# A change to a kernel

A Trainium2 kernel in Tile. Each change is traced through the code before it is run; then its result is given, and at the end why.

## The inputs

From the reference program:

~~~python
D_MODEL = 1024
BATCH = 1
SEQ = 2048
DEPTH = 1
PLE_DIM = 256
MIX_WIDTH = D_MODEL
GDN_WIDTH = MIX_WIDTH // 2
HGRN_WIDTH = MIX_WIDTH - GDN_WIDTH
HEAD_DIM = 128
GDN_HEADS = GDN_WIDTH // HEAD_DIM
HGRN_HEADS = HGRN_WIDTH // HEAD_DIM
CONV_WIDTH = 4
GDN_CHUNK = 64
HGRN_CHUNK = 16
D_FF = 4 * D_MODEL
EPS = 1e-6
OFF_GDN_QKV = 0
OFF_GDN_Z = OFF_GDN_QKV + 3 * GDN_WIDTH
OFF_GDN_A = OFF_GDN_Z + GDN_WIDTH
OFF_GDN_B = OFF_GDN_A + GDN_HEADS
OFF_HG_F = OFF_GDN_B + GDN_HEADS
OFF_HG_I = OFF_HG_F + HGRN_WIDTH
OFF_HG_Q = OFF_HG_I + HGRN_WIDTH
OFF_HG_G = OFF_HG_Q + HGRN_WIDTH
IN_COLS = OFF_HG_G + HGRN_WIDTH
kernel_name = 'hymba_gdn_hgrn2_sandwich_ple'
_drawn_inputs = setup_inputs
def setup_inputs(seed: int = 0) -> dict:
    key = jax.random.key(seed)
    ks = jax.random.split(key, 20)
    f32 = jnp.float32
    nrm = lambda k, shape, scale: scale * jax.random.normal(k, shape, f32)
    gain = lambda k, shape: 1.0 + 0.02 * jax.random.normal(k, shape, f32)
    return {
        'x': jax.random.normal(ks[0], (BATCH, SEQ, D_MODEL), f32),
        'p': jax.random.normal(ks[1], (DEPTH, BATCH, SEQ, PLE_DIM), f32),
        'pre_mix_norm': gain(ks[2], (DEPTH, D_MODEL)),
        'w_in': nrm(ks[3], (DEPTH, D_MODEL, IN_COLS), D_MODEL ** -0.5),
        'gdn_conv': nrm(ks[4], (DEPTH, CONV_WIDTH, 3 * GDN_WIDTH), CONV_WIDTH ** -0.5),
        'gdn_a_log': jnp.log(jax.random.uniform(ks[5], (DEPTH, GDN_HEADS), f32, 1.0, 16.0)),
        'gdn_dt_bias': nrm(ks[6], (DEPTH, GDN_HEADS), 0.1),
        'gdn_norm': gain(ks[7], (DEPTH, HEAD_DIM)),
        'hgrn_lb_logits': nrm(ks[8], (DEPTH, HGRN_WIDTH), 1.0),
        'hgrn_norm': gain(ks[9], (DEPTH, HEAD_DIM)),
        'w_out': nrm(ks[10], (DEPTH, MIX_WIDTH, D_MODEL), MIX_WIDTH ** -0.5),
        'post_mix_norm': gain(ks[11], (DEPTH, D_MODEL)),
        'pre_mlp_norm': gain(ks[12], (DEPTH, D_MODEL)),
        'w_mlp_up': nrm(ks[13], (DEPTH, D_MODEL, D_FF), D_MODEL ** -0.5),
        'w_mlp_down': nrm(ks[14], (DEPTH, D_FF, D_MODEL), D_FF ** -0.5),
        'post_mlp_norm': gain(ks[15], (DEPTH, D_MODEL)),
        'w_ple_proj': nrm(ks[16], (DEPTH, PLE_DIM, D_MODEL), PLE_DIM ** -0.5),
        'ple_norm': gain(ks[17], (DEPTH, D_MODEL)),
        'w_ple_gate': nrm(ks[18], (DEPTH, D_MODEL, D_MODEL), D_MODEL ** -0.5),
    }
def setup_inputs(seed=0):
    import zlib
    import numpy as np
    out = dict(_drawn_inputs(seed))
    spreads = {}
    factors = {'gdn_a_log': 4.188,
     'gdn_dt_bias': 8.0,
     'gdn_norm': 21.2,
     'hgrn_norm': 15.867,
     'post_mix_norm': 10.544,
     'pre_mlp_norm': 14.339,
     'post_mlp_norm': 18.501,
     'ple_norm': 36.394}
    for name, (base, spread) in spreads.items():
        noise = np.random.default_rng([zlib.crc32(name.encode()), seed]).standard_normal(out[name].shape)
        drawn = base * np.exp(spread * noise) if base else spread * noise
        out[name] = __import__('jax').numpy.asarray(drawn.astype(out[name].dtype))
    for name, factor in factors.items():
        out[name] = (out[name] * factor).astype(out[name].dtype)
    return out
~~~

## The kernel

This version passes the check below. Parts that the changes do not touch are left out, as marked.

~~~python
from contextlib import ExitStack
from functools import partial
import numpy as np
import concourse.bass as bass
import concourse.tile as tile
from concourse import mybir
from concourse._compat import with_exitstack
F32 = mybir.dt.float32
F32R = mybir.dt.float32r
BF16 = mybir.dt.bfloat16
U32 = mybir.dt.uint32
AF = mybir.ActivationFunctionType
ALU = mybir.AluOpType
AX = mybir.AxisListType
PSUM = bass.MemoryType.PSUM
DRAM = bass.MemoryType.DRAM
P = 128
T = 2048
D = 1024
KD = D // P
QT = 512
NQ = T // QT
NC = QT // P
FF = 4096
PLE = 256
EPS = 1e-6
LEVELS = (1, 2, 4, 8, 16, 32, 64)
SB = 32
NB = P // SB
GR = P // (NC * NB)
GC = SB // GR
R_PREMIX, R_POSTMIX, R_PREMLP, R_POSTMLP, R_PLE = 0, 8, 16, 24, 32
R_GNORM, R_HNORM, R_LB, R_CONV = 40, 41, 42, 46
N_ROWS = R_CONV + 48
C_IDENT, C_NEG, C_UNIT, C_MASK = 0, 1, 3, 4
N_CONST = C_MASK + len(LEVELS)
OUT_STEPS = (1, 5) + tuple(range(7, 20)) + (20, 26)
MLP_STEPS = (1, 5) + tuple(range(7, 25, 2))
AMID_STEPS = (1, 5) + tuple(range(12, 39, 3))
A_STEPS = ((3, 6, 7, 8, 9, 10, 12, 14) + tuple(range(16, 24)) + (24, 26, 28, 30, 32, 34, 36)
           + tuple(o for c in range(38, 54, 4) for o in (c, c + 1.5, c + 2.5))
           + (53, 55, 57, 59, 60, 61, 63, 64))
I_STEPS = (22,)
B_STEPS = (24, 26, 28, 30, 32, 34, 36, 38, 40, 42, 44, 45, 46, 48, 50, 52, 53, 54, 56, 57)
A_AHEAD = (-8, -6)
A_FIRST = (3, 7, 8, 8, 9, 10, 12, 14) + tuple(range(16, 24)) + (24, 26, 29, 32, 34, 36, 37)
A_LAST = (A_STEPS[:16] + (24, 25, 27, 28, 29, 30, 31) + tuple(range(32, 44))
          + (44, 46, 48, 49, 50, 51, 53, 54))
B_LAST = tuple(range(24, 34)) + (35, 36, 37, 39, 41, 42, 43, 44, 46, 47)
LAST = 44
def constants():
# ... lines 52 to 57 left out
    c[:, C_UNIT] = (i % SB == GC * (j % GR) + i // SB)
    for n, s in enumerate(LEVELS):
        if s == 1:
            m = j // 2 == i % (P // 2)
# ... lines 62 to 66 left out
def trunk(ctx, tc, x, xT, pT, vecs, w_in, w_ab, gdn_a_log, gdn_dt_bias, w_out, w_up, w_down,
          w_ple, w_gate, consts, out):
    nc = tc.nc
    V, S, G, PE = nc.vector, nc.scalar, nc.gpsimd, nc.tensor
    cp = ctx.enter_context(tc.tile_pool(name="cp", bufs=1))
    ra = ctx.enter_context(tc.tile_pool(name="ra", bufs=10))
    wctx = ctx.enter_context(ExitStack())
    wp = wctx.enter_context(tc.tile_pool(name="wp", bufs=3, side="right"))
    st = ctx.enter_context(tc.tile_pool(name="st", bufs=2))
    sm = ctx.enter_context(tc.tile_pool(name="sm", bufs=3))
    dr = ctx.enter_context(tc.tile_pool(name="dr", bufs=1, space=DRAM))
    pm = ctx.enter_context(tc.tile_pool(name="pm", bufs=2, space=PSUM))
    pp = ctx.enter_context(tc.tile_pool(name="pp", bufs=4, space=PSUM))
    ph = pp
    po = ctx.enter_context(tc.tile_pool(name="po", bufs=2, space=PSUM))
    def bank(name, pool=None):
        return (pool or pm).tile([P, QT], F32, tag="ps", name=name)
    def blk(c):
        return slice(c * P, (c + 1) * P)
    mixers = ctx.enter_context(ExitStack())
    cm = mixers.enter_context(tc.tile_pool(name="cm", bufs=1))
    cst = cm.tile([P, N_CONST, P], F32, name="cst")
    rows = cp.tile([N_ROWS, P], F32, name="rows")
    dec = cp.tile([4, 2], F32, name="dec")
    ident = cst[:, C_IDENT, :]
    negm = cst[:, C_NEG : C_NEG + 2, :]
    unit = cst[:, C_UNIT, :].rearrange("p (g i) -> p g i", i=SB)
    mask = [cst[:, C_MASK + n, : P if n else P // 2] for n in range(len(LEVELS))]
    cols = cp.tile([P, N_ROWS], F32, name="cols")
    ple_w = cp.tile([P, KD], F32, name="ple_w")
    def col(r):
        return cols[:, r : r + 1]
    lg = cols[:, R_LB : R_LB + 4]
    bounds = cp.tile([P, 5, 4], F32, name="bounds")
    lb, lb1, ha, hna, hb = (bounds[:, i] for i in range(5))
    nexpa = cp.tile([4, 1], F32, name="nexpa")
    def vectors():
        ps = bank("ps_rows", pp)
# ... lines 105 to 117 left out
    mhalf = cp.tile([P, NC], F32, name="mhalf")
    V.memset(mhalf, -0.5)
    one = cm.tile([P, P], F32, name="one")
    ones = cp.tile([P, P], F32R, name="ones")
    V.memset(one, 1.0)
    V.tensor_copy(ones, one)
    def rsqrt(v):
        G.tensor_tensor(v, v, mhalf, ALU.pow)
    def split(t, eng, raw):
        S.activation(t[:, 0], raw, AF.Copy)
        eng.tensor_tensor(t[:, 1], raw, t[:, 0], ALU.subtract)
    def weights(name, src, k=KD):
        w = wp.tile([P, 2, k, P], F32R, tag="whl", name=f"w_{name}")
        raw = wp.tile([P, k, P], F32, tag="raw", name=f"raw_{name}", bufs=2)
        nc.sync.dma_start(raw, src)
        split(w, G, raw)
        return w
    cached, sumd = {}, {}
    def keep(key, w):
        c = dr.tile([P, 2 * KD * P], F32, name=f"cache_{key}")
        nc.sync.dma_start(c, w.bitcast(F32).rearrange("p h k n -> p (h k n)"))
        cached[key] = c
    def reload(key, name):
        w = wp.tile([P, 2, KD, P], F32R, tag="whl", name=f"w_{name}")
        nc.sync.dma_start(w.bitcast(F32).rearrange("p h k n -> p (h k n)"), cached[key])
        return w
    def gemm(ps, terms):
        n = len(terms)
        for i, (a, b) in enumerate(terms):
            PE.matmul(ps, a, b, start=i == 0, stop=i == n - 1)
    def project(ps, w, xt):
        terms = []
        for k, xk in enumerate(xt):
            terms += [(w[:, 0, k, :], xk[:, 0, :]), (w[:, 0, k, :], xk[:, 1, :]), (w[:, 1, k, :], xk[:, 0, :])]
        gemm(ps, terms)
    def operand(pool, src, name, scale=None, rsb=None, raw=None, stage=None):
        if raw is None:
            raw = stage.tile([P, QT], F32, tag="ld", name=f"raw_{name}", bufs=2)
            nc.sync.dma_start(raw, src)
        if scale is not None:
            V.scalar_tensor_tensor(raw, raw, scale, rsb, ALU.mult, ALU.mult)
        t = pool.tile([P, 2, QT], F32R, tag="ring", name=name)
        split(t, V, raw)
        return t
    def plain(t):
        return t[:, 1].bitcast(F32)
    def split_in_place(t):
        S.activation(t[:, 0], plain(t), AF.Copy)
        V.tensor_tensor(t[:, 1], plain(t), t[:, 0], ALU.subtract)
    pair, turns = [False], [0]
    def squares(acc, src, k, name, eng=V):
        if acc is None:
            acc = st.tile([P, QT], F32, tag="acc", name=f"acc_{name}", bufs=3)
            S.activation(acc, src, AF.Square)
        else:
            turns[0] += 1
            if pair[0] and turns[0] % 2:
                sq = st.tile([P, QT], F32, tag="late", name=f"sq_{name}_{k}")
            else:
                sq = st.tile([P, QT], F32, tag="sq", name=f"sq_{name}_{k}", bufs=1)
            S.activation(sq, src, AF.Square)
            eng.tensor_tensor(acc, acc, sq, ALU.add)
        return acc
    def spread(m, name):
        rd = dr.tile([1, QT], F32, name=f"rd_{name}")
        nc.sync.dma_start(rd.rearrange("o (p n) -> (o p) n", n=NC), m)
        return rd
    def spread_load(rd, name, pool=None, tag="rsb", bufs=2):
        rsb = (pool or st).tile([P, QT], F32, tag=tag, name=f"rsb_{name}", bufs=bufs)
        nc.sync.dma_start(rsb, rd.broadcast_to([P, QT]))
        return rsb
    def row_norm(acc, scale, eps, name):
        out = []
        for _ in norm_steps(acc, scale, eps, name, out.append):
            pass
        return out[0]
    def tok(q):
        return slice(q * QT, (q + 1) * QT)
    mixd = [[dr.tile([P, QT], F32, name=f"mixd{q}_{k}") for k in range(KD)] for q in range(NQ)]
    h1d = [[dr.tile([P, QT], F32, name=f"h1d{q}_{k}") for k in range(KD)] for q in range(NQ)]
    h2d = [[dr.tile([P, QT], F32, name=f"h2d{q}_{k}") for k in range(KD)] for q in range(NQ)]
    ed = [[dr.tile([P, QT], F32, name=f"ed{q}_{k}") for k in range(KD)] for q in range(NQ)]
    ple_r = [None] * NQ
    def norm_steps(acc, scale, eps, name, done, pool=None):
        hl = st.tile([P, 2, QT], F32R, tag="hl", name=f"hl_{name}", bufs=1)
        split(hl, V, acc)
        yield
        ps = bank(f"nrm_{name}", pool or pp)
        PE.matmul(ps, ones, hl[:, 0, :], start=True, stop=False)
        PE.matmul(ps, ones, hl[:, 1, :], start=False, stop=True)
        row = acc[0:1, :]
        S.activation(row, ps[0:1, :], AF.Copy)
        sd = dr.tile([1, QT], F32, name=f"sd_{name}")
        nc.sync.dma_start(sd, row)
        yield
        m = sm.tile([P, NC], F32, tag="m", name=f"m_{name}")
# ... lines 214 to 218 left out
        rd = dr.tile([1, QT], F32, name=f"rd_{name}")
        nc.sync.dma_start(rd.rearrange("o (p n) -> (o p) n", n=NC), m)
        done(rd)
    def stage_ple(i, name):
        raw = wp.tile([P, KD, P], F32, tag="raw", name=f"raw_{name}", bufs=2)
        nc.sync.dma_start(raw.rearrange("p (d k) n -> p d k n", k=2),
                          w_ple[4 * i : 4 * i + 4].rearrange("d p k n -> p d k n"))
        def ready(eng):
            w = wp.tile([P, 2, KD, P], F32R, tag="whl", name=f"w_{name}")
            for half in range(2):
                sl = slice(half * KD // 2, (half + 1) * KD // 2)
                split(w[:, :, sl], eng, raw[:, sl])
            return w
        return ready
    def embed_tile(q, d, w, pt, accs, pool, bufs):
        ps = bank(f"mme_{q}_{d}")
        project(ps, w[:, :, 2 * (d % 4) : 2 * (d % 4) + 2], pt)
        e = pool.tile([P, QT], F32, tag="ld", name=f"e{q}_{d}", bufs=bufs)
        S.activation(e, ps, AF.Copy)
        accs[q] = squares(accs[q], ps, d, f"e{q}")
        return lambda: nc.sync.dma_start(ed[q][d], e)
    ctx.enter_context(tc.manual_schedule(engines={mybir.EngineType.PE}))
    x_r, xts, accs = {}, {0: []}, {0: None, 1: None}
    turn, second = [0], []
    def next_pool():
        turn[0] += 1
        return ra if (turn[0] - 1) % 28 < 10 else second[0]
    xin = {}
    def mix_operands(q):
        xin[q] = []
        for k in range(KD):
            t = next_pool().tile([P, 2, QT], F32R, tag="ring", name=f"mixT{q}_{k}")
            nc.sync.dma_start(plain(t), mixd[q][k])
            split_in_place(t)
            xin[q].append(t)
            yield
    order = [(q, d) for q in range(NQ) for d in range(KD)]
    staged_out, ready, RAW = {}, {}, 3
    def stage_out(j):
        if j < len(order) and order[j][0] < RAW:
            raw = wp.tile([P, KD, P], F32, tag="raw", name=f"raw_out{j}", bufs=2)
            nc.sync.dma_start(raw, w_out[order[j][1]])
            staged_out[j] = raw
    def ready_out(j):
        if j >= len(order):
            return
        if j not in staged_out:
            ready[j] = reload(f"out{order[j][1]}", f"out{j}")
            return
        ready[j] = wp.tile([P, 2, KD, P], F32R, tag="whl", name=f"w_out{j}")
        split(ready[j], V, staged_out.pop(j))
        if order[j][0] == 0:
            keep(f"out{order[j][1]}", ready[j])
    clock, agenda = [0], {}
    def tick():
        for gen in agenda.pop(clock[0], ()):
            next(gen, None)
        clock[0] += 1
    def half():
        for gen in agenda.pop(clock[0] - 0.5, ()):
            next(gen, None)
    with ExitStack() as ectx:
        es = ectx.enter_context(tc.tile_pool(name="es", bufs=1))
        with tc.manual_schedule(engines={mybir.EngineType.SP, mybir.EngineType.Activation, mybir.EngineType.DVE}):
            ple0 = stage_ple(0, "plea0")
            praw = [es.tile([P, 2, QT], F32, name=f"praw{q}") for q in range(2)]
            nc.sync.dma_start(praw[0], pT[:, tok(0)].rearrange("(k p) t -> p k t", p=P))
            rows4 = x[tok(0), :].rearrange("(p c) d -> p c d", c=NC)
            xs = es.tile([P, NC, D], F32, name="xs")
            for c in range(0, NC, 2):
# ... lines 289 to 292 left out
            nc.sync.dma_start(dec[:, 1:2], gdn_dt_bias.rearrange("o h -> h o"))
            nc.sync.dma_start(praw[1], pT[:, tok(1)].rearrange("(k p) t -> p k t", p=P))
            ple1 = stage_ple(1, "plea1")
            xraw = es.tile([P, KD, QT], F32, name="xraw")
            def load_xraw(ks):
                for k in ks:
                    nc.sync.dma_start(xraw[:, k : k + 2],
                                      xT[k * P : (k + 2) * P, tok(0)].rearrange("(k p) t -> p k t", p=P))
            load_xraw((0, 2))
            ple = [ple0(V), None]
            pts = [[operand(ra, None, f"pT{q}_{k}", raw=praw[q][:, k]) for k in range(2)] for q in range(1)]
            ss = sm.tile([P, NC], F32, tag="ss", name="ss_x0")
# ... lines 305 to 324 left out
            def scale_x(k):
                if k < KD:
                    V.scalar_tensor_tensor(xraw[:, k], xraw[:, k], col(R_PREMIX + k), rsb, ALU.mult, ALU.mult)
            def put_x():
                k = len(xts[0])
                xts[0].append(operand(ra, None, f"xt0_{k}", raw=xraw[:, k]))
            for d, q in [(d, 1) for d in range(4)] + [(d, q) for d in range(4, KD) for q in range(2)]:
                stores.append(embed_tile(q, d, ple[d // 4], pts[q], accs, es, 9))
                stores.pop(0)()
                if done:
                    scale_x(len(done) - 1)
                if len(done) > 4:
                    put_x()
                done.append(d)
            while len(xts[0]) < KD:
                put_x()
            for f in stores:
                f()
    with mixers as mctx:
        mp = mctx.enter_context(tc.tile_pool(name="mp", bufs=1))
        m2 = mctx.enter_context(tc.tile_pool(name="m2", bufs=2))
        def flat(t):
            return t.rearrange("p a b -> p (a b)")
        def mt(name, tag, bufs=1, shape=(P, NC, P)):
            return mp.tile(list(shape), F32, tag=tag, name=name, bufs=bufs)
        hist = mp.tile([P, 12, 3], F32, name="hist")
        bound = mp.tile([P, 12, 3], F32, name="bound")
        V.memset(bound, 0.0)
        um = {lev: mp.tile([P, NC // 2, P], F32, name=f"um{lev}") for lev in (5, 6)}
        part = {lev: mp.tile([P, NC // 2, P], F32, name=f"part{lev}") for lev in (5, 6)}
        xt_full = mp.tile([P, NC, P], F32, name="xt_full")
# ... lines 356 to 358 left out
        for h in range(8):
            s0 = mp.tile([P, P], F32, tag=f"S{h}", name=f"S{h}_0", bufs=2)
            G.memset(s0, 0.0)
            state[h] = s0
        def x_scale(q):
            ss2 = sm.tile([P, 2, NC], F32, tag="ss2", name=f"ss2_x{q}")
            rows4 = x[tok(q), :].rearrange("(p c) d -> p c d", c=NC)
            halves, loaded = [(c, a) for c in range(NC) for a in range(2)], []
            for i in range(len(halves) + 1):
                if i < len(halves):
                    c, a = halves[i]
                    t = m2.tile([P, QT], F32, tag="ld", name=f"xs{q}_{c}_{a}", bufs=2)
# ... lines 371 to 377 left out
            ss = sm.tile([P, NC], F32, tag="ss", name=f"ss_x{q}")
# ... lines 379 to 383 left out
        def stage(name, src, k=KD):
            raw = wp.tile([P, k, P], F32, tag="raw", name=f"raw_{name}", bufs=2)
            nc.sync.dma_start(raw, src)
            def ready():
                w = wp.tile([P, 2, k, P], F32R, tag="whl", name=f"w_{name}")
                split(w, V, raw)
                return w
            return ready
        def decays(ps, q):
            gb = mt(f"gb_{q}", "gb", 1, (36, QT))
            sp = m2.tile([4, QT], F32, tag="tmp", name=f"sp_{q}")
            se = m2.tile([4, QT], F32, tag="th", name=f"se_{q}")
# ... lines 396 to 406 left out
            gd = dr.tile([4, QT], F32, name=f"gd{q}")
# ... lines 408 to 418 left out
            gcol = sm.tile([P, NC, 36], F32, tag="gcol", name=f"gcol_{q}", bufs=2)
# ... lines 420 to 422 left out
        def boundary():
            w = cols[:, R_CONV : R_CONV + 36].rearrange("p (t j) -> p t j", t=3)
            V.tensor_tensor(bound, hist, w[:, 0, :, None].broadcast_to([P, 12, 3]), ALU.mult)
            for tap, n in ((1, 2), (2, 1)):
                t = sm.tile([P, 12, n], F32, tag="bt", name=f"bt{tap}", bufs=1)
                V.tensor_tensor(t, hist[:, :, tap:], w[:, tap, :, None].broadcast_to([P, 12, n]), ALU.mult)
                V.tensor_tensor(bound[:, :, :n], bound[:, :, :n], t, ALU.add)
        def conv_silu(ps, j, name, tag, bufs, back):
            acc = m2.tile([P, QT], F32, tag="tmp", name=f"acc_{name}")
# ... lines 432 to 437 left out
            y = m2.tile([P, QT], F32, tag=tag, name=f"y_{name}", bufs=bufs)
            def last():
                if back:
                    S.activation(even(y), even(acc), AF.Silu)
                    S.activation(odd(y), odd_back(acc), AF.Silu)
                else:
                    S.activation(y, acc, AF.Silu)
            call(clock[0] + 1, last)
            return y
        def by_pair(t):
            return t.rearrange("p (n two) i -> p n two i", two=2)
        def odd_back(t):
            return t.rearrange("p (n two b i) -> p n two b i", two=2, b=NB, i=SB)[:, :, 1, ::-1]
        def odd(t):
            return t.rearrange("p (n two b i) -> p n two b i", two=2, b=NB, i=SB)[:, :, 1]
        def even(t):
            return t.rearrange("p (n two i) -> p n two i", two=2, i=P)[:, :, 0]
        def turned(src, name, pool=None):
            ps = bank(f"t_{name}", pool)
            for c in range(NC):
                PE.transpose(ps[:, blk(c)], src[:, blk(c)], ident)
            return ps
        def gate(ps, name):
            zt = m2.tile([P, QT], F32, tag="zt", name=f"zt_{name}", bufs=4)
            S.activation(zt, ps, AF.Silu)
            return zt
        def finish(q, h, pso, zt, extra, eps, n):
            og = st.tile([P, QT], F32, tag="late", name=f"og_{n}")
            sq = st.tile([P, QT], F32, tag="acc", name=f"osq_{n}", bufs=3)
# ... lines 467 to 479 left out
        def rows_of(g):
            return slice(g * SB, (g + 1) * SB)
        def gdn_mixer(q, h, live):
# ... lines 483 to 489 left out
            cd = sm.tile([P, NC], F32, tag="cd", name=f"cd_{n}")
            tail = sm.tile([P, NC], F32, tag="tail", name=f"tail_{n}")
# ... lines 492 to 502 left out
            ssk = sm.tile([P, NC], F32, tag="ssk", name=f"ssk_{n}")
            rk = sm.tile([P, NC], F32, tag="rk", name=f"rk_{n}")
            both_cc = sm.tile([P, 2, NC], F32, tag="cc", name=f"cc_{n}")
            cc, ncc = both_cc[:, 0], both_cc[:, 1]
            inv = sm.tile([P, NC], F32, tag="inv", name=f"inv_{n}")
            psk = turned(kT, f"k{n}", pp)
            ktail = mt(f"kt_{n}", "ktail", 2)
            for c in range(NC):
                junk = m2.tile([P, P], BF16, tag="jk", name=f"jk_{n}_{c}")
# ... lines 512 to 525 left out
            q2 = m2.tile([P, QT], F32, tag="q2", name=f"q2_{n}")
# ... lines 527 to 549 left out
            ud = dr.tile([NC, NB, SB, SB], F32, name=f"ud_{n}")
# ... lines 551 to 579 left out
            xd = dr.tile([NC, NB, SB, SB], F32, name=f"xd_{n}")
# ... lines 581 to 590 left out
            def pairs(out, lhsT, rhs):
                for p in range(2):
                    PE.matmul(out[:, p], lhsT[:, p], rhs[:, p], start=True, stop=True)
            def two(t):
                return t.rearrange("p (n two) i -> p n (two i)", two=2)
            def pair_bank(name):
                return bank(f"{name}_{n}", pp)[:, : QT // 2].rearrange("p (a i) -> p a i", a=2)
# ... lines 598 to 626 left out
            for c in range(NC):
# ... lines 628 to 630 left out
                r = m2.tile([P, P], F32, tag="r", name=f"r_{n}_{c}", bufs=1)
# ... lines 632 to 635 left out
                w = m2.tile([P, P], F32, tag="w", name=f"w_{n}_{c}")
# ... lines 637 to 640 left out
                s2 = mp.tile([P, P], F32, tag=f"S{h}", name=f"S_{n}_{c}", bufs=2)
# ... lines 642 to 647 left out
        def side(t, n, s, late):
            h = n // 2
            return bass.AP(t.tensor, t.offset + (s if late else 0),
                           [list(t.ap[0]), [h - s if late else h + s, 2], [2 * s, h // (2 * s)], [1, s]])
        def side_of_chunks(t, s, late):
            return bass.AP(t.tensor, t.offset + (s if late else 0),
                           [list(t.ap[0]), [QT // 2 - s if late else QT // 2 + s, 2], [P, 2], [2 * s, P // (2 * s)], [1, s]])
        def fold(dst, src, func, scale=1.0):
            for odd in range(2):
                t = src.rearrange("p (n two t) -> p n two t", two=2, t=P)[:, :, odd]
                S.activation(dst[:, odd * QT // 2 : (odd + 1) * QT // 2].rearrange("p (n t) -> p n t", t=P),
                             t[:, :, ::-1] if odd else t, func, scale=scale)
        def hgrn_mixer(q, h, live):
# ... lines 661 to 669 left out
            def by_half(t, s):
                return t.rearrange("p (a n s) -> p a n s", a=2, s=s)
# ... lines 672 to 680 left out
            for lev, s in enumerate(LEVELS):
# ... lines 682 to 707 left out
                if 2 * s < P:
                    keys = m2.tile([P, QT // 2], F32, tag="keys", name=f"keys_{n}_{lev}")
# ... lines 710 to 724 left out
            s3 = mp.tile([P, NC - 1, P], F32, tag="Sx", name=f"Sx_{n}")
            s = [state[4 + h]] + [s3[:, c] for c in range(NC - 1)]
            s.append(mp.tile([P, P], F32, tag=f"S{4 + h}", name=f"S_{n}", bufs=2))
# ... lines 728 to 744 left out
        def to_k(ps, q, h, g, b):
            g["k"] = conv_silu(ps, 4 + h, f"kg{q}_{h}", "kT", 2, True)
        def to_q(ps, q, h, g, b):
            g["q"] = conv_silu(ps, h, f"qg{q}_{h}", "qT", 2, False)
        def to_v(ps, q, h, g, b):
            g["v"] = conv_silu(ps, 8 + h, f"vg{q}_{h}", "vT", 1, True)
        def to_z(ps, q, h, g, b):
            g["z"] = gate(ps, f"zg{q}_{h}")
        def to_f(ps, q, h, g, b):
            n = f"h{q}_{h}"
            th = m2.tile([P, QT], F32, tag="th", name=f"th_{n}")
            fold(th, ps, AF.Tanh, 0.5)
            f = m2.tile([P, QT], F32, tag="f", name=f"f_{n}", bufs=1)
            qk = m2.tile([P, 2, QT], F32, tag="qk", name=f"qk_{n}")
            S.activation(f, th, AF.Identity, scale=ha[:, h : h + 1], bias=hb[:, h : h + 1])
            S.activation(qk[:, 1], th, AF.Identity, scale=hna[:, h : h + 1], bias=ha[:, h : h + 1])
            b["f"], b["qk"] = f, qk
        def to_i(ps, q, h, g, b):
            iT = m2.tile([P, QT], F32, tag="tmp", name=f"iT_h{q}_{h}")
            fold(iT, ps, AF.Copy)
            b["i"] = iT
        def turn_i(q, h, b):
            n = f"h{q}_{h}"
            v = m2.tile([P, NC, P], F32, tag="v", name=f"v_{n}", bufs=2)
            S.activation(flat(v), turned(b.pop("i"), f"i{n}", ph), AF.Copy)
            b["v"] = v
            yield
        def to_hq(ps, q, h, g, b):
            fold(b["qk"][:, 0], ps, AF.Silu)
        def to_hg(ps, q, h, g, b):
            b["z"] = gate(ps, f"gh{q}_{h}")
        KINDS = ((4, to_k), (0, to_q), (8, to_v), (12, to_z), (16, to_f), (20, to_i), (24, to_hq), (28, to_hg))
        decay = {}
        works = []
        def at(t, gen, offsets):
            for o in offsets:
                agenda.setdefault(t + o, []).append(gen)
        def call(t, fn):
            def once():
                fn()
                yield
            at(t, once(), (0,))
        STEPS = SPT = 3
# ... lines 788 to 804 left out
        def stage_work(j):
            if j < len(works) and works[j][3] == 0:
                staged[j] = stage(works[j][0], works[j][2])
        def split_work(j):
            if j < len(works):
                split_w[j] = staged.pop(j)() if j in staged else reload(works[j][1], works[j][0])
        def keep_work(j):
            if works[j][3] == 0:
                keep(works[j][1], split_w[j])
        def load_x(q):
            rsb = spread_load(x_r[q], f"x{q}", m2, "rsx", 1)
            raws = {}
            def load(k):
                raws[k] = m2.tile([P, QT], F32, tag="ld", name=f"raw_xt{q}_{k}", bufs=2)
                nc.sync.dma_start(raws[k], xT[blk(k), tok(q)])
            def scale(k):
                V.scalar_tensor_tensor(raws[k], raws[k], col(R_PREMIX + k), rsb, ALU.mult, ALU.mult)
            def ready(k):
                t = ra.tile([P, 2, QT], F32R, tag="ring", name=f"xt{q}_{k}")
                split(t, V, raws.pop(k))
                xts[q].append(t)
# ... lines 826 to 829 left out
            for k in (2, 4):
                t = wp.tile([P, 2, QT], F32, tag="raw", name=f"raw_xt{q}_{k}", bufs=2)
# ... lines 832 to 846 left out
        def down_sums(g):
            a = [wp.tile([P, 2, QT], F32, tag="raw", name=f"wd{g}_{i}", bufs=2) for i in range(2)]
# ... lines 849 to 858 left out
            for i, names in enumerate((("2", "3"), ("4", "1"))):
                c = dr.tile([P, 2 * QT], F32, name=f"sumd{g}_{i}")
# ... lines 861 to 913 left out
            def first_outs():
                for j in range(2):
                    ps = held[j] = bank(f"mmo_0_{j}")
                    w = ready.pop(j)
                    for i in range(3 * KD):
                        k, term = i // 3, i % 3
                        PE.matmul(ps, w[:, term // 2, k, :], xin[0][k][:, term % 2, :], start=i == 0, stop=i == 3 * KD - 1)
                        if i % 8 == 7:
                            yield
# ... lines 923 to 942 left out
    ctx.enter_context(tc.tile_pool(name="pad", bufs=1)).tile([P, 48], F32, name="pad")
    second.append(ctx.enter_context(tc.tile_pool(name="rb", bufs=18, reuse_waits="tile")))
    f2 = ctx.enter_context(tc.tile_pool(name="f2", bufs=1, reuse_waits="tile"))
    octx = ctx.enter_context(ExitStack())
    tp = octx.enter_context(tc.tile_pool(name="tp", bufs=2, reuse_waits="tile"))
    beat = [0]
    def later(gen, offsets):
        for o in offsets:
            agenda.setdefault(clock[0] + o, []).append(gen)
    def mm(ps, a, b, start, stop):
        if beat[0] % 8 == 0:
            tick()
        beat[0] += 1
        PE.matmul(ps, a, b, start=start, stop=stop)
    def product(ps, w, xt, start=True, stop=True):
        terms = []
        for wk, xk in zip(w, xt):
            terms += [(wk[0], xk[:, 0, :]), (wk[0], xk[:, 1, :]), (wk[1], xk[:, 0, :])]
        n = len(terms)
        for i, (a, b) in enumerate(terms):
            mm(ps, a, b, start and i == 0, stop and i == n - 1)
    def columns(*tiles):
        return [(t[:, 0, k, :], t[:, 1, k, :]) for t in tiles for k in range(t.shape[2])]
    def ytile(name):
        return f2.tile([P, QT], F32, tag="y", name=name, bufs=16)
    def late(src, name):
        t = st.tile([P, QT], F32, tag="late", name=name)
        nc.sync.dma_start(t, src)
        return t
    h1_r = [None] * NQ
    def rstd_steps(acc, scale, eps, name, done, pool=None, home=None, wait=False):
        hl = st.tile([P, 2, QT], F32R, tag="hl", name=f"hl_{name}", bufs=1)
        split(hl, V, acc)
        yield
        ps = bank(f"nrm_{name}", pool or pp)
        PE.matmul(ps, ones, hl[:, 0, :], start=True, stop=False)
        PE.matmul(ps, ones, hl[:, 1, :], start=False, stop=True)
        r = home() if home else st.tile([P, QT], F32, tag="rsb", name=f"r_{name}", bufs=2)
        t = st.tile([P, QT], F32, tag="sq", name=f"rr_{name}", bufs=1)
        V.tensor_scalar(acc, ps, scale, eps, ALU.mult, ALU.add)
        S.activation(r, acc, AF.Ln)
        S.activation(r, r, AF.Exp, scale=-0.5)
        S.activation(t, r, AF.Square)
        V.tensor_tensor(t, t, acc, ALU.mult)
        V.tensor_scalar(t, t, -0.5, 1.5, ALU.mult, ALU.add)
        V.tensor_tensor(r, r, t, ALU.mult)
        if wait:
            yield
        done(r)
    def row_of(rows, q):
        def store(r):
            rows[q] = dr.tile([1, QT], F32, name=f"row{len(kept_rows)}")
            kept_rows.append(rows[q])
            nc.sync.dma_start(rows[q], r[0:1, :])
        return store
    kept_rows = []
    def residual(q, y_of, rsb, skip, gain, dst, name, sums=None):
# ... lines 1000 to 1016 left out
        return total
    def residual_by_dma(q, ys, rsb, skip, gain, dst, name, sums):
        total, lag = None, 5
        for d in range(KD + lag):
            yield
            if d < KD:
                V.scalar_tensor_tensor(ys[d], ys[d], col(gain + d), rsb, ALU.mult, ALU.mult)
                G.dma_start(ys[d], skip(d), accum_op=ALU.add)
            if d >= lag:
                total = squares(total, ys[d - lag], d - lag, f"{sums}{q}")
                nc.sync.dma_start(dst[d - lag], ys[d - lag])
        yield
        return total
    def normed(q, ys, acc, skip, gain, dst, name, sums=None, pool=None):
        rd = []
        yield from rstd_steps(acc, 1.0 / D, EPS, f"{name}{q}", rd.append, pool)
        if name == "o":
            total = yield from residual_by_dma(q, ys, rd[0], skip, gain, dst, name, sums)
        else:
            total = yield from residual(q, lambda d: ys[d], rd[0], skip, gain, dst, name, sums)
        if sums is not None:
            yield from rstd_steps(total, 1.0 / D, EPS, f"{sums}{q}", partial(h1_r.__setitem__, q), pool,
                                  lambda: tp.tile([P, QT], F32, tag="rsn", name=f"rn{q}"))
    o_r = {}
    def passed(q):
        rsb = spread_load(o_r[q], f"po{q}")
        def y_of(d):
            y = ytile(f"yp{q}_{d}")
            nc.sync.dma_start(y, yod[q][d])
            return y
        total = yield from residual(q, y_of, rsb, lambda d: xT[blk(d), tok(q)], R_POSTMIX, h1d[q], "p", "h")
        yield from rstd_steps(total, 1.0 / D, EPS, f"h{q}", row_of(h1_r, q), po, wait=True)
    yod = {q: [dr.tile([P, QT], F32, name=f"yod{q}_{d}") for d in range(KD)] for q in (2, 3)}
    def run(gen):
        for _ in gen:
            pass
    tops = {}
    def moving(half, n, k, raw):
        x = next_pool().tile([P, 2, QT], F32R, tag="ring", name=f"t{n}_{half}_{k}")
        split(x, V, raw)
        tops[half][n].append(x)
    def start_operands(half):
        tops[half] = {n: [] for n in ("11", "3", "1", "2", "21", "4", "22")}
    first_b = {}
    def early_operands():
        start_operands(0)
        for k in range(KD // 2):
            for n, kk in (("11", k), ("21", k + KD // 2)):
                b = first_b[kk] = ytile(f"be_{kk}")
                nc.sync.dma_start(b, h1d[0][kk])
                V.scalar_tensor_tensor(b, b, col(R_PREMLP + kk), h1_r[0], ALU.mult, ALU.mult)
                moving(0, n, k, b)
                yield
    def up_operands(half, rsb):
        qs = (2 * half, 2 * half + 1)
        early = half in tops
        if not early:
            start_operands(half)
        for k in range(KD // 2):
            n = f"{half}_{k}"
            b11, b21, b12, b22, t3, t2, t4 = (once(lambda i=i: ytile(f"b{i}_{n}")) for i in range(7))
            if early:
                b11, b21 = (lambda k=k: first_b[k]), (lambda k=k: first_b[k + KD // 2])
            for b, s, kk in ((b12, 1, k), (b22, 1, k + KD // 2), (b11, 0, k), (b21, 0, k + KD // 2)):
                if early and s == 0:
                    continue
                nc.sync.dma_start(b(), h1d[qs[s]][kk])
                V.scalar_tensor_tensor(b(), b(), col(R_PREMLP + kk), rsb[s], ALU.mult, ALU.mult)
            yield
            if not early:
                moving(half, "11", k, b11())
            V.tensor_tensor(t3(), b22(), b12(), ALU.subtract)
# ... lines 1089 to 1094 left out
            moving(half, "2", k, t2())
            if not early:
                moving(half, "21", k, b21())
            yield
# ... lines 1099 to 1102 left out
    def once(make):
        kept = []
        def get():
            if not kept:
                kept.append(make())
            return kept[0]
        return get
    prep, x = None, {}
    def u_block(n, t, raw):
        x[n] = t
        split(t.rearrange("p h k n -> p h (k n)"), V, raw)
    def two_blocks(*them):
        w = wp.tile([P, 2, KD, P], F32R, tag="whl", name=f"w_u{them[0][0]}")
        halves = [w[:, :, : KD // 2], w[:, :, KD // 2 :]]
        for t, it in zip(halves, them):
            if it:
                u_block(it[0], t, it[1])
        return halves[1]
    pair[0] = True
    for j, (q, d) in enumerate(order):
        if d == 0:
            ys, acc = [], None
            if q < 2:
                later(mix_operands(q + 1), range(2, 18, 2))
            if q == 1:
                later(mix_operands(3), range(17, 25))
        ready_out(j + 2)
        stage_out(j + 3)
        if j == len(order) - 5:
            u_raw = [wp.tile([P, 2, QT], F32, tag="raw", name=f"u_raw{i}", bufs=2) for i in range(2)]
            a1, a2 = w_up[0], w_up[FF // P // 2]
            for t, i, src in ((u_raw[0], 0, a1[:, : KD // 2]), (u_raw[1], 1, a1[:, KD // 2 :]),
                              (u_raw[0], 1, a2[:, : KD // 2]), (u_raw[1], 0, a2[:, KD // 2 :])):
                nc.sync.dma_start(t[:, i].rearrange("p (k n) -> p k n", n=P), src)
        if j == len(order) - 2:
            two_blocks(("11", u_raw[0][:, 0]), ("12", u_raw[1][:, 1]))
        if j == len(order) - 1:
            (a11, a21), (s1, s4) = ((t[:, 0], t[:, 1]) for t in u_raw)
            b22 = two_blocks(("22", s1), None)
# ... lines 1142 to 1146 left out
        if (q, d) == (2, 1):
            early = early_operands()
            later(early, range(0, 2 * KD, 2))
        if prep is None and h1_r[1] is not None:
            run(early)
            prep = up_operands(0, h1_r)
            later(prep, range(0, 24, 1))
        if j in held:
            ps = held.pop(j)
        else:
            ps = bank(f"mmo_{q}_{d}", pp)
            product(ps, columns(ready.pop(j)), xin[q])
        y = ytile(f"yo{q}_{d}") if q < 2 else tp.tile([P, QT], F32, tag="stg", name=f"yo{q}_{d}")
        S.activation(y, ps, AF.Copy)
        acc = squares(acc, ps, d, f"o{q}")
        ys.append(y)
        if q >= 2:
            nc.sync.dma_start(yod[q][d], y)
        if d == KD - 1 and q < 2:
            later(normed(q, ys, acc, lambda d, q=q: xT[blk(d), tok(q)], R_POSTMIX, h1d[q], "o", "h"), OUT_STEPS)
        elif d == KD - 1:
            later(rstd_steps(acc, 1.0 / D, EPS, f"o{q}", row_of(o_r, q), po, wait=True), OUT_STEPS[:2] + (9,))
    u_block("2", two_blocks(("1", s1), None), a11)
    u_block("4", wp.tile([P, 2, KD // 2, P], F32R, tag="raw", name="w_u4", bufs=2), s4)
# ... lines 1171 to 1174 left out
    bp, blocks = [ctx.enter_context(tc.tile_pool(name="b2", bufs=2, reuse_waits="tile"))], [0]
    def turn_block(shape, dtype, name):
        n, blocks[0] = blocks[0], blocks[0] + 1
        return bp[0 if n % 10 < 2 else 1].tile(shape, dtype, tag="blk", name=name)
    def block(name):
        return turn_block([P, 2, KD // 2, P], F32R, name)
    NG = FF // P // 2
    def up_weights(half, g, x):
# ... lines 1183 to 1190 left out
        def to(k, raw):
            x[k] = block(f"wu{k}_{n}")
            split(x[k].rearrange("p h k n -> p h (k n)"), V, raw)
        to("11", a["11"])
        s1 = ytile(f"s1_{n}")
# ... lines 1196 to 1212 left out
    STRASSEN_DOWN = True
    hidd = {}
    def keep_hidden(half, g, n, t):
        hidd[half, n, g] = dr.tile([P, QT], F32, name=f"hid{n}_{half}_{g}")
        nc.sync.dma_start(hidd[half, n, g], t)
    def down_quadrant(i, j, g):
        return w_down[blk(g + NG * j), i * D // 2 : (i + 1) * D // 2]
    def hidden(half, g, c):
        n = f"{half}_{g}"
        keep_hidden(half, g, "22", c["22"])
        if not STRASSEN_DOWN:
            yield
            keep_hidden(half, g, "12", c["12"])
# ... lines 1226 to 1235 left out
    def up(half, g, x, between, together=False):
# ... lines 1237 to 1239 left out
        def add(new, old, ps):
            if old != new:
                c[new] = ytile(f"u{new}_{n}")
            V.tensor_tensor(c[new], c[old], ps, ALU.add)
        pools = (pp, pp, pm, po, pp, pp, pm, po)
        seven = (("11", "11"), ("12", "21"), ("2", "2"), ("3", "3"), ("22", "4"), ("1", "1"), ("4", "22"))
        for i, (w, m) in enumerate(seven):
            for gen in between.get(i, ()):
                next(gen, None)
            if i == 2 and stored:
                next(stored.pop(0), None)
            if i in (3, 6):
                k = "11" if i == 3 else "21"
                keep_hidden(half, g, k, c[k])
            if together and i == 2:
                rest = seven[2:]
                sums = [bank(f"u{w}_{n}", pool) for (w, m), pool in zip(rest, pools[2:])]
                for them in ((1, 2), (0, 3, 4)):
                    for k in range(KD // 2):
                        for r in them:
                            w, m = rest[r]
                            product(sums[r], columns(x[w])[k : k + 1], t[m][k : k + 1], k == 0, k == KD // 2 - 1)
            if together and i >= 2:
                ps = sums[i - 2]
            else:
# ... lines 1265 to 1289 left out
    if STRASSEN_DOWN:
        DOWN = (("11", "11"), ("12", "21"), ("2", "2"), ("3", "3"), ("22", "4"), ("1", "1"), ("4", "22"))
    else:
        DOWN = (("11", "11"), ("12", "21"), ("21", "11"), ("22", "21"), ("11", "12"), ("12", "22"), ("21", "12"),
                ("22", "22"))
    ND = len(DOWN) * NG
    LOOK = 3
# ... lines 1297 to 1315 left out
    def down_pairs(half):
        for j in range(LOOK):
            down_pair(half, j)
            yield
    def down(half, between):
        qs = (2 * half, 2 * half + 1)
        acc = [None, None]
        y = {}
        def close(s, tiles):
            for d, t in enumerate(tiles):
                acc[s] = squares(acc[s], t, f"{len(y)}_{d}", f"y{qs[s]}", G)
        def end(s, pool):
            ys = y["11"] + y["21"] if s == 0 else y["12"] + y["22"]
            later(normed(qs[s], ys, acc[s], lambda d, q=qs[s]: h1d[q][d], R_POSTMLP, h2d[qs[s]], "y", pool=pool),
                  MLP_STEPS if s else AMID_STEPS)
        def copies(ps, n):
            y[n] = [ytile(f"y{n}_{half}_{d}") for d in range(4)]
            for t, b in zip(y[n], ps):
                S.activation(t, b, AF.Copy)
        def sums(ps, n, m):
            new = y[m] if n == m else [ytile(f"y{n}_{half}_{d}") for d in range(4)]
            for t, u, b in zip(new, y[m], ps):
                V.tensor_tensor(t, u, b, ALU.add)
            y[n] = new
# ... lines 1340 to 1386 left out
    def gate_operands(q):
        xin[q] = []
        for k in range(KD):
            t = next_pool().tile([P, 2, QT], F32R, tag="ring", name=f"h2T{q}_{k}")
            nc.sync.dma_start(plain(t), h2d[q][k])
            split_in_place(t)
            xin[q].append(t)
            yield
    gated = {}
    def gate_weights(half, d):
        if d >= KD:
            half, d = half + 1, d - KD
        if half > 1:
            return
        gated[half, d] = []
        for k in range(2):
            raw = ytile(f"rg_{half}_{d}_{k}")
            nc.sync.dma_start(raw.rearrange("p (k n) -> p k n", n=P), w_gate[d][:, k * KD // 2 : (k + 1) * KD // 2])
            t = block(f"wg_{half}_{d}_{k}")
            split(t.rearrange("p h k n -> p h (k n)"), V, raw)
            gated[half, d].append(t)
    def first_gates():
        for d in range(2):
            gate_weights(0, d)
            yield
# ... lines 1412 to 1416 left out
    bp.append(ctx.enter_context(tc.tile_pool(name="bp", bufs=8, side="right", reuse_waits="tile")))
# ... lines 1418 to 1456 left out
    def embedded(q, d, rsb):
        t = turn_block([P, 2, QT], F32, f"eg{q}_{d}")
        nc.sync.dma_start(t[:, 0], ed[q][d])
        V.scalar_tensor_tensor(t[:, 0], t[:, 0], ple_w[:, d : d + 1], rsb, ALU.mult, ALU.mult)
        return t
# ... lines 1462 to 1513 left out
def tiles(w):
    k, n = w.shape
    return w.reshape(k // P, P, n // P, P).transpose(2, 1, 0, 3)
def kernel(x, p, pre_mix_norm, w_in, gdn_conv, gdn_a_log, gdn_dt_bias, gdn_norm, hgrn_lb_logits,
# ... lines 1518 to 1538 left out
    for name, v in given:
        v = np.ascontiguousarray(v)
        arrays[f"in_{name}_dram"] = v
        args.append(nc.dram_tensor(f"in_{name}_dram", v.shape, mybir.dt.from_np(v.dtype),
                                   kind="ExternalInput").ap())
    args.append(nc.dram_tensor("out_0_dram", (D, T), F32, kind="ExternalOutput").ap())
# ... lines 1545 to 1549 left out
~~~

## The check

Each version is built for the chip and then run in the instruction-level simulator with its race detector on. The run must end, and the outputs must be finite and agree with the reference within bounds. A version can fail by a data race, a semaphore race, a deadlock, NaN or inf, wrong values, a read of memory that it has not written, or a refusal by the build. The simulator fills memory that was never written with NaN and refuses most reads of bytes that still belong to an earlier tile. Tile gives a tile its slot at its first write; tiles of one tag take their slots in the order in which the code first writes them, while other ready work may be reordered; a deadlock over slots is found when the kernel is built.

## Change 1, to the kernel above

~~~diff
--- before.py
+++ after.py
@@ -34,6 +34,7 @@
 N_ROWS = R_CONV + 48
 C_IDENT, C_NEG, C_UNIT, C_MASK = 0, 1, 3, 4
 N_CONST = C_MASK + len(LEVELS)
+OUT_ORDER = ("00 01 02 03 04 12 13 14 05 06 15 07 16 17 10 11 20 21 30 22 31 23 32 24 33 34 25 26 27 35 36 37")
 OUT_STEPS = (1, 5) + tuple(range(7, 20)) + (20, 26)
 MLP_STEPS = (1, 5) + tuple(range(7, 25, 2))
 AMID_STEPS = (1, 5) + tuple(range(12, 39, 3))
@@ -252,23 +253,20 @@
             split_in_place(t)
             xin[q].append(t)
             yield
-    order = [(q, d) for q in range(NQ) for d in range(KD)]
-    staged_out, ready, RAW = {}, {}, 3
-    def stage_out(j):
-        if j < len(order) and order[j][0] < RAW:
-            raw = wp.tile([P, KD, P], F32, tag="raw", name=f"raw_out{j}", bufs=2)
-            nc.sync.dma_start(raw, w_out[order[j][1]])
-            staged_out[j] = raw
-    def ready_out(j):
-        if j >= len(order):
-            return
-        if j not in staged_out:
-            ready[j] = reload(f"out{order[j][1]}", f"out{j}")
-            return
-        ready[j] = wp.tile([P, 2, KD, P], F32R, tag="whl", name=f"w_out{j}")
-        split(ready[j], V, staged_out.pop(j))
-        if order[j][0] == 0:
-            keep(f"out{order[j][1]}", ready[j])
+    order = [(int(s[0]), int(s[1])) for s in OUT_ORDER.split()]
+    load_of = [d if q == 0 or (q == 1 and d >= 2) else KD + d for q, d in order]
+    last_use = {n: j for j, n in enumerate(load_of)}
+    staged_out, ready = {}, {}
+    def ready_at(n):
+        return 0 if n < 3 else last_use[n - 3] + 1
+    def stage_at(n):
+        return 0 if n < 4 else ready_at(n - 2) + 1
+    def stage_out(n):
+        staged_out[n] = wp.tile([P, KD, P], F32, tag="raw", name=f"raw_out{n}", bufs=2)
+        nc.sync.dma_start(staged_out[n], w_out[n % KD])
+    def ready_out(n):
+        ready[n] = wp.tile([P, 2, KD, P], F32R, tag="whl", name=f"w_out{n}")
+        split(ready[n], V, staged_out.pop(n))
     clock, agenda = [0], {}
     def tick():
         for gen in agenda.pop(clock[0], ()):
@@ -1119,15 +1117,19 @@
                 u_block(it[0], t, it[1])
         return halves[1]
     pair[0] = True
+    early = None
+    made, square_sums = {q: [None] * KD for q in range(NQ)}, {q: None for q in range(NQ)}
     for j, (q, d) in enumerate(order):
-        if d == 0:
-            ys, acc = [], None
-            if q < 2:
-                later(mix_operands(q + 1), range(2, 18, 2))
-            if q == 1:
-                later(mix_operands(3), range(17, 25))
-        ready_out(j + 2)
-        stage_out(j + 3)
+        if j == 0:
+            later(mix_operands(1), range(0, 8))
+            later(mix_operands(2), range(12, 36, 3))
+            later(mix_operands(3), range(31, 47, 2))
+        for n in range(2, 2 * KD):
+            if ready_at(n) == j:
+                ready_out(n)
+        for n in range(3, 2 * KD):
+            if stage_at(n) == j:
+                stage_out(n)
         if j == len(order) - 5:
             u_raw = [wp.tile([P, 2, QT], F32, tag="raw", name=f"u_raw{i}", bufs=2) for i in range(2)]
             a1, a2 = w_up[0], w_up[FF // P // 2]
@@ -1144,7 +1146,7 @@
             V.tensor_tensor(a11, s1, a11, ALU.subtract)
             V.tensor_tensor(s4, s4, a11, ALU.subtract)
             u_block("3", b22, a21)
-        if (q, d) == (2, 1):
+        if early is None and h1_r[0] is not None:
             early = early_operands()
             later(early, range(0, 2 * KD, 2))
         if prep is None and h1_r[1] is not None:
@@ -1155,16 +1157,16 @@
             ps = held.pop(j)
         else:
             ps = bank(f"mmo_{q}_{d}", pp)
-            product(ps, columns(ready.pop(j)), xin[q])
+            product(ps, columns(ready[load_of[j]]), xin[q])
         y = ytile(f"yo{q}_{d}") if q < 2 else tp.tile([P, QT], F32, tag="stg", name=f"yo{q}_{d}")
         S.activation(y, ps, AF.Copy)
-        acc = squares(acc, ps, d, f"o{q}")
-        ys.append(y)
+        acc = square_sums[q] = squares(square_sums[q], ps, d, f"o{q}")
+        made[q][d] = y
         if q >= 2:
             nc.sync.dma_start(yod[q][d], y)
-        if d == KD - 1 and q < 2:
-            later(normed(q, ys, acc, lambda d, q=q: xT[blk(d), tok(q)], R_POSTMIX, h1d[q], "o", "h"), OUT_STEPS)
-        elif d == KD - 1:
+        if all(of != q for of, _ in order[j + 1 :]) and q < 2:
+            later(normed(q, made[q], acc, lambda d, q=q: xT[blk(d), tok(q)], R_POSTMIX, h1d[q], "o", "h"), OUT_STEPS)
+        elif all(of != q for of, _ in order[j + 1 :]):
             later(rstd_steps(acc, 1.0 / D, EPS, f"o{q}", row_of(o_r, q), po, wait=True), OUT_STEPS[:2] + (9,))
     u_block("2", two_blocks(("1", s1), None), a11)
     u_block("4", wp.tile([P, 2, KD // 2, P], F32R, tag="raw", name="w_u4", bufs=2), s4)
~~~

### Trace

1. The diff, hunk by hunk.
- `OUT_ORDER` replaces the q-major order of the 32 output products.
- `load_of`, `last_use`, `ready_at` and `stage_at` replace `stage_out(j)`/`ready_out(j)`. The `keep`/`reload` path goes. Tags are `whl` (3 slots) and `raw` (2 slots).
- Loop head: `mix_operands(1..3)` are queued at j=0 at new offsets (tag `ring`, 10+18 slots).
- `early` starts once `h1_r[0]` is set.
- The product reads `ready[load_of[j]]`. Running square sums are kept per q (tag `acc`, 3 slots), and `made[q][d]` replaces `ys`.
- `normed` and `rstd_steps` are queued at each q's last product.

2. The order by j: 0–4 = 00..04, 5–7 = 12,13,14, 8,9 = 05,06, 10 = 15, 11 = 07, 12,13 = 16,17, 14,15 = 10,11, 16,17 = 20,21, 18 = 30, 19 = 22, 20 = 31, 21 = 23, 22 = 32, 23 = 24, 24,25 = 33,34, 26–28 = 25,26,27, 29–31 = 35,36,37. All 32 pairs occur once. `load_of` is 0,1,2,3,4,2,3,4,5,6,5,7,6,7,8,9,8,9,8,10,9,11,10,12,11,12,13,14,15,13,14,15.

3. Is a weight ready before use, in a free slot? `last_use` for 0..15 is 0,1,5,6,7,10,12,13,18,20,22,24,25,29,30,31. `ready_at` for 3..15 is 1,2,6,7,8,11,13,14,19,21,23,25,26. First uses are 3,4,8,9,11,14,15,19,21,23,26,27,28, each later. `last_use` rises steadily, so load n takes the place of n-3. `w_out[n % KD]` gives the right column block: load 10 is `w_out[2]` for (2,2). This closes.

4. Raw slots: `stage_at` for 3..15 is 0,1,2,3,7,8,9,12,14,15,20,22,24. Each comes before its `ready_at`, and after the split of n-2. `u_raw` at j=27 follows the split of 15 at j=26. `two_blocks` at j=30 and j=31 takes the slots of loads 13 and 14, whose last uses are 29 and 30. This closes.

5. Ticks: `mm` calls `tick()` every 8 matmuls, and a product has 24, so there are 3 ticks. j=0 and j=1 come from `held` and give none. Counting the clock from the loop start, product j runs ticks 3(j-2) to 3(j-2)+2. `xin[1]` is filled at ticks 0..7, and j=5 starts at tick 9. `xin[2]` ends at 33 and is first used at 42. `xin[3]` ends at 45 and is first used at j=18, tick 48. Its tiles numbered 28 and up start at tick 39, after `xin[0]`'s last product at j=11. The operands close.

6. `OUT_STEPS` has 17 offsets: 1, 5, 7..19, 20, 26. In `normed`, the first `next` does the split. The second does the norm matmuls and r, and stops at d=0's yield. Call n then runs body n-3 of `residual_by_dma`. The first square sum, `if d >= lag` with `lag = 5`, is call 8, offset 12. Calls 16 and 17 (offsets 20 and 26) are the second `rstd_steps`.
- q=0: last product j=11, clock 30. Calls at 31, 35; total `acc_h0` first written at 42; `hl_h0` at 50; the final call at 56.
- q=1: last product j=15, clock 42. Calls at 43, 47; total `acc_h1` first written at 54; `hl_h1` at 62; the final call at 68.
Does tag `hl` (one slot) overlap? The spans are 31–35, 43–47, 50–56, 62–68: no. Do the `rsb` spans exceed two? r for o0 spans 35–44 and for o1 47–56: no.

7. Do the `ytile` slots hold? 16 `yo` tiles fill the 16 slots. `be_0` comes once `h1_r[0]` is set at tick 56, so at j=21, tick 57. All q=0 stores are issued by tick 49. Taken in ring order, `be_5` at 67 would need yo1_2, stored at 56. This closes.

8. Does tag `acc`, `bufs=3`, hold? Lifetimes in `squares` and `rstd_steps` (the last reader is `V.tensor_tensor(t, t, acc, ALU.mult)`):
- acc of o0: j=0 to 35. acc of o1: j=5 to 47.
- acc of h0: 42 to 56.
- acc of o2: first written after j=16's product (clock 45), needed until 86, since q=2 ends at j=28 (clock 81, plus 5).
- acc of o3: first written after j=18 (clock 51), needed until 95.
- acc of h1: first written at 54.
At 54 the tiles h0, o2 and o3 hold all three slots, so h1 is a fourth. Previously o3 began after j=24, and h0 ended at 44, so this crowding is new.

9. Is it only a delay? ScalarE work may be reordered, so h1's first Square can wait while h0 finishes at tick 56. What h0's end needs must be checked: hl (tick 50), PE matmuls in fixed order, then `t = st.tile(..., tag="sq", ..., bufs=1)` for `rr_h0`. V's read of acc h0 writes this `t`, so h0 is released only after `rr_h0` has its slot.

10. What precedes `rr_h0` on tag `sq`? At tick 55 the q=1 generator runs body 6: `squares(total, ...)` with acc not None. Its scratch is `late` on an odd turn and `sq` on an even one. Counted within the loop: o-square increments before tick 55 are 10 by j=11, 14 by j=15, then j=17 and j=19 make 16. The h0 sums at 43..49 add 7, giving 23. The call at tick 55 is the 24th. So its parity is that of the count before the loop. The printed earlier calls are `embed_tile`'s, 7 increments per q, giving 14 or 28 for two or four tiles, both even. The calls for q=2,3 are in parts left out, but they do not change the parity if complete. So the scratch takes tag `sq`, the only slot.

11. The cycle. That scratch is freed by `eng.tensor_tensor(acc, acc, sq, ALU.add)` on acc h1, which needs h1's first Square, which needs an `acc` slot. h0's slot needs `rr_h0`, which comes later in code order on tag `sq` and so waits for the scratch. At tick 56 the q=0 generator was queued first, but the tick-55 scratch still precedes it. Can o2 or o3 free a slot instead? Both need later squares, every second one of which goes through the same blocked `sq` slot, so no. The PSUM readers are held up too. Nothing breaks the ring.

12. Remaining places: `made[q]` is full when `normed` starts, since the `all(of != q ...)` test holds only at each q's last product. `o_r[2]` is now set at tick 90 instead of 75. Where `passed(2)` starts is left out and is not judged. The removed `keep`/`reload` leaves no printed reader of the out cache.

13. Forecast: weights, operands and values line up, so wrong values are unlikely. The fault met first is the slot cycle between `acc` (four live tiles on three slots) and the single `sq` slot, found when the kernel is built. The remaining doubt is the parity of `turns` from the unseen parts: an odd start would send the scratch to `late` and leave only a delay.

Verdict before the run: it deadlocks (chance of passing: 14 in 100).

### Result

The version deadlocked.

~~~text
DeadlockException: Deadlock detected!
Tile acc_h1_13026 (needed by I-13027, InstActivation from kernel.py::172) is waiting for a slot of tag 'acc' of pool 'st' (bufs=3); all of that tag's slots are held by acc_h0_12826, acc_o2_12874, acc_o3_12978.
Tile sq_h1_5_13117 (needed by I-13118, InstActivation from kernel.py::179) is waiting for a slot of tag 'late' of pool 'st' (bufs=2); all of that tag's slots are held by sq_h1_2_13065, sq_h1_3_13087.
Tile rr_h0_13055 (needed by I-13059, InstActivation from kernel.py::983) is waiting for a slot of tag 'sq' of pool 'st' (bufs=1); all of that tag's slots are held by sq_h1_1_13039.
Tile w_out14_13288 (needed by I-13289, InstActivation from kernel.py::128) is waiting for a slot of tag 'whl' of pool 'wp' (bufs=3); all of that tag's slots are held by w_out11_12981, w_out12_13083, w_out13_13191.
Tile u_raw0_13402 (needed by I-13404, InstDMACopy from kernel.py::1138) is waiting for a slot of tag 'raw' of pool 'wp' (bufs=2); all of that tag's slots are held by raw_out14_13141, raw_out15_13237.
Tile mmo_3_3_13239 (needed by I-13240, InstMatmult from kernel.py::954) is waiting for a slot of tag 'ps' of pool 'pp' (bufs=4); all of that tag's slots are held by mmo_2_3_13086, mmo_2_4_13194, mmo_3_1_13023, mmo_3_2_13143.
If the tiles on a line above must be live at the same time, raise bufs= for their tag or give some of them another tag.
  line 1547, in kernel: with tile.TileContext(nc) as tc:
~~~

## Trying a fix

Steps 8 to 11 found it: `acc_h1` is the fourth tile behind `acc_h0`, `acc_o2` and `acc_o3`, and `rr_h0` waits on `sq_h1_1`. A repair can give `acc_h1` another home; tag `rsb` has a free slot from tick 54 to 68.

~~~diff
--- before.py
+++ after.py
@@ -169,5 +169,6 @@
     def squares(acc, src, k, name, eng=V):
         if acc is None:
-            acc = st.tile([P, QT], F32, tag="acc", name=f"acc_{name}", bufs=3)
+            tag, bufs = ("rsb", 2) if name == "h1" else ("acc", 3)
+            acc = st.tile([P, QT], F32, tag=tag, name=f"acc_{name}", bufs=bufs)
             S.activation(acc, src, AF.Square)
         else:
~~~

`acc` then holds at most three tiles. On `rsb`, r of o0 ends at 44, r of o1 spans 47 to 56, `acc_h1` spans 54 to 68, and r of o2 comes at 86, so two slots suffice. No space is added. The remaining risk is a hidden wait: moving operands now wait for `xin[2]` until j=28, and the places where `passed` starts are left out. Chance of passing: 77 in 100.

The patched version passed the check.

The run confirms the new home for `acc_h1` and shows no second fault; the patched version was not run on a chip. The patch cures the fault for the check, keeps the whole change and adds no slot. It gives up spare room: both `rsb` slots are taken from 54 to 56. The starts of `passed` rest on left-out lines, and the pass shows no fault there. The numbers of the try hold.

## Why change 1 failed

The deciding rule is the check's: tiles of one tag are first written in the order in which the code writes them. A scratch tile on the one `sq` slot therefore goes before a later user of that slot, even when its own release waits on that later user.

The old q-major order protected these lines: `acc_h0` was last read at tick 44, before `acc_h1` began at tick 54, and the o3 accumulator began only after j=24.

On a chip. The build stops while the instructions are being ordered, so no program exists and nothing reaches a chip.

The trace in hindsight. The forecast reached the real cause. Steps 8 to 11 decided it, and their ticks hold on a recount.

Step 7 is false in "`be_5` at 67": `early_operands` makes kk = 0, 4, 1, 5, 2, 6 at 57, 59, 61, 63, 65, 67, so `be_5` falls at 63 and `be_6` at 67. Its conclusion stands.

Step 10 rested partly on a guess about `turns` before the loop. The message settles it, naming `sq_h1_1` on `sq`. Step 12 left `passed(2)` open because its start is left out; the patched version passed with that start unchanged.

To carry over. When a change reorders work whose delayed steps share small tags, place each tile's first write and last read on one clock. Then look for a tile, written earlier on a tag whose slots are all taken (here the one slot of `sq`), whose release needs the very slot that a later user of that tag must free.
